# A change to a kernel

A Trainium2 kernel in raw Bass. Each change is traced through the code before it is run; then its result is given, and at the end why.

## The inputs

From the reference program:

~~~python
D_MODEL = 1024
BATCH = 1
SEQ = 256
DEPTH = 2
N_CONV_LAYERS = DEPTH // 2
N_MLA_LAYERS = DEPTH - N_CONV_LAYERS
CONV_WIDTH = 3
V_HEAD_DIM = 128
N_HEADS = D_MODEL // V_HEAD_DIM
QK_NOPE_DIM = 128
QK_ROPE_DIM = 64
KV_LORA_RANK = D_MODEL // 4
Q_LORA_RANK = 3 * D_MODEL // 8
D_FF = -(-8 * D_MODEL // (3 * 256)) * 256
ROPE_THETA = 10000.0
RMS_EPS = 1e-6
Q_BLOCK = 128
DEPTH_2 = 1
EPS = 1e-6
GRID_W = 64
D_MIX = D_MODEL
GLA_HEADS = 4
GLA_DK = 64
GLA_DV = 128
GLA_KEY_WIDTH = GLA_HEADS * GLA_DK
GLA_WIDTH = GLA_HEADS * GLA_DV
GLA_GATE_RANK = 16
GLA_GATE_NORM = 16.0
GLA_CHUNK = 64
ATT_HEADS = 8
ATT_KV_HEADS = 2
ATT_HEAD_DIM = 64
ATT_WIDTH = ATT_HEADS * ATT_HEAD_DIM
ATT_KV_WIDTH = ATT_KV_HEADS * ATT_HEAD_DIM
N_GROUPS = 8
EXPERTS_PER_GROUP = 8
N_EXPERTS = N_GROUPS * EXPERTS_PER_GROUP
TOP_K = 2
D_EXPERT = 512
MOE_BLOCK = 128
D_IN = 2336
_drawn_inputs = setup_inputs
def setup_inputs(seed=0):
    out = dict(first_inputs(seed))
    for name, value in second_inputs(seed + 1).items():
        if name != "x":
            out[name + "_2"] = value
    return out
def setup_inputs(seed=0):
    import zlib
    import numpy as np
    out = dict(_drawn_inputs(seed))
    spreads = {}
    factors = {'conv_ffn_norm_g': 3.571,
     'kv_norm_g': 6.471,
     'kv_latent_norm_g': 5.748,
     'mla_norm_g': 8.0,
     'mla_q_norm_g': 8.0,
     'mla_ffn_norm_g': 3.34,
     'gla_up_fwd_bias_2': 3.766,
     'gla_up_bwd_bias_2': 4.036,
     'gla_out_gain_2': 4.461,
     'q_norm_gain_2': 3.543,
     'k_norm_gain_2': 4.444,
     'att_out_gain_2': 4.831,
     'norm2_gain_2': 2.947,
     'b_group_2': 8.0,
     'b_expert_2': 7.219,
     'final_gain_2': 2.826}
    for name, (base, spread) in spreads.items():
        noise = np.random.default_rng([zlib.crc32(name.encode()), seed]).standard_normal(out[name].shape)
        drawn = base * np.exp(spread * noise) if base else spread * noise
        out[name] = __import__('jax').numpy.asarray(drawn.astype(out[name].dtype))
    for name, factor in factors.items():
        out[name] = (out[name] * factor).astype(out[name].dtype)
    return out
~~~

## The kernel

This version passes the check below. Parts that the changes do not touch are left out, as marked.

~~~python
import concourse.bass as bass
from concourse import mybir
import numpy as np
F32 = mybir.dt.float32
F32R = mybir.dt.float32r
I32 = mybir.dt.int32
U32 = mybir.dt.uint32
ALU = mybir.AluOpType
ACT = mybir.ActivationFunctionType
AX = mybir.AxisListType.X
P = 128
T = 256
TT = T // P
D = 1024
KD = D // P
EPS = 1e-6
DFF = 2816
JC = D // 256
# ... lines 19 to 27 left out
AH, AKV, AD = 8, 2, 64
NG, EPG = 8, 8
NE = NG * EPG
DE = 512
CAP = 32
QUAD = P // CAP
# ... lines 34 to 73 left out
        at, n = CONST[name]
# ... lines 75 to 87 left out
    for tt in range(TT):
# ... lines 89 to 91 left out
        at = CONST["ax_cos"][0] + 32 * tt
        c[:, at:at + 32] = np.cos(ang)
        at = CONST["ax_sin"][0] + 32 * tt
# ... lines 95 to 99 left out
def program(nc, a, consts_d, out):
    sems, chained = {}, {}
    def s(name):
        name = chained.get(name, name)
        if name not in sems:
            sems[name] = nc.alloc_semaphore(name)
        return sems[name]
    stages = {}
    for kind, runs in (
            ("acc", [(t, 2) for t in ("cv", "ffn1", "mla", "ffn2", "mix")]),
# ... lines 110 to 116 stand in the diff
            ("T", [("cv", 4), ("ffn1", 4), ("mla", 4), ("ffn2", 4), ("n1", 4), ("n2", 4)]),
            ("hi", [("cvx", 4), ("ffn1x", 4), ("mlaq", 4), ("mlax", 4), ("cq", 2), ("cl", 1), ("ffn2x", 4), ("n1x", 4), ("og", 2),
                    ("mo", 2)]),
            ("lo", [("cvx", 4), ("ffn1x", 4), ("mlaq", 4), ("mlax", 4), ("cq", 2), ("cl", 1), ("ffn2x", 4), ("n1x", 4), ("og", 2),
                    ("mo", 2)]),
            ("h", [("cv", 3), ("ffn1", 3), ("mla", 3), ("ffn2", 3), ("mix", 3)])):
# ... lines 123 to 134 left out
    def mark(name, n):
        sem, base = stages.get(name, (name, 0))
        return s(sem), base + n
# ... lines 138 to 147 left out
    h = sb("h", [P, TT, D])
    x_slots = sb("x_slots", [P, 4, UNIT])
    at = nc.lookup_mloc(x_slots).addr
# ... lines 151 to 155 left out
    small = sb("small", [P, 256])
    WORK = 14336
    work = sb("work", [P, WORK])
    ps = nc.alloc_psum_tensor("ps", [P, 8, 512], F32)
    def const(name):
        at, n = CONST[name]
        return cst[:, at:at + n]
    ident = const("ident")
    def col(name, i=0):
        return pcol[:, ROWS[name] + i:ROWS[name] + i + 1]
    def wk(at, n):
        assert at + n <= WORK
        return work[:, at:at + n]
    def bank(b, n=512, at=0):
        return ps[:, b, at:at + n]
    def num(u, i=None):
        return u if i is None else i * RAW + u
    def load(sp, u, unit, i=None):
        src, n = unit
        if u >= RAW:
            sp.wait_ge(s("raw_read"), num(u - RAW + 1, i))
        sp.dma_start(raw[:, u % RAW, 0:n], src).then_inc(s(f"raw_full{u % RAW}"), 16)
    def split_hi(act, u, n, i=None):
# ... lines 179 to 182 left out
        act.activation(w_split[:, u % SPLIT, 0, 0:n], raw[:, u % RAW, 0:n], ACT.Copy).then_inc(s("hi_done"), 1)
# ... lines 184 to 189 left out
        at = slice(n * half, n * half + n)
        dve.wait_ge(s("hi_done"), u + 1)
        return dve.tensor_tensor(w_split[:, u % SPLIT, 1, at], raw[:, u % RAW, at], w_split[:, u % SPLIT, 0, at].bitcast(F32), ALU.subtract)
    def first_hi(act):
        half = UNIT // 2
        act.wait_ge(s("first_half"), 16)
        act.activation(w_split[:, 0, 0, 0:half], raw[:, 0, 0:half], ACT.Copy).then_inc(s("first_hi"), 1)
        act.wait_ge(s("raw_full0"), 16)
        act.activation(w_split[:, 0, 0, half:UNIT], raw[:, 0, half:UNIT], ACT.Copy).then_inc(s("hi_done"), 1)
    def first_lo(dve):
        half = UNIT // 2
# ... lines 201 to 234 left out
    def by_token(pe, u, outs, x, chunks, k, c, n, first, last_unit, cols=None, i=None, between=None, ready=None, tiles=range(TT)):
        unit_ready(pe, u, i)
        hi, lo = weights(u, k, c)
        for tt in tiles:
            for part in range(len(outs[tt])):
                for q, ch in enumerate(chunks):
                    if ready is not None and tt == 0 and part == 0 and q % 2 == 0:
                        pe.wait_ge(*mark(ready, ch // 2 + 1))
                    cs = slice(part * n, part * n + n) if cols is None else cols
                    last = passes(pe, outs[tt][part], x[0][:, ch, tt * P:(tt + 1) * P], x[1][:, ch, tt * P:(tt + 1) * P],
                                  hi[:, q, cs], lo[:, q, cs], first and q == 0, last_unit and q == len(chunks) - 1)
                if between is not None and (tt, part) in ((0, 1), (1, 0)):
# ... lines 247 to 253 left out
    def clear_acc(pe, prev=None):
        if prev is not None:
            pe.wait_ge(*mark(f"{prev}_h", 3))
        for tt in range(TT):
            for part in range(2):
                pe.matmul(ACC[tt][part][:, 0:P], zeros[:, :], zeros[:, :], start=True, stop=False, skip_group_check=True)
# ... lines 260 to 301 left out
    SQ = (2048, 8448)
    def square(act, tag, q, tt):
# ... lines 304 to 307 left out
        act.activation(wk(SQ[tag == "n2"], D), x, ACT.Square, accum_out=small[:, tt:tt + 1]).then_inc(s("all_ssq"), 1)
    def norm_act(act, tag, after):
        for tt in range(TT):
            act.wait_ge(*after(tt))
            square(act, tag, tt, tt)
    def tile_rstd_pool(pool, tag, q, tt):
        pool.wait_ge(*mark(f"{tag}_mean", q + 1))
        pool.tensor_tensor(small[:, 4 + tt:5 + tt], small[:, 2 + tt:3 + tt], const("half")[:, 0:1], ALU.pow).then_inc(s("all_rstd"), 1)
    def norm_pool(pool, tag):
        for tt in range(TT):
            tile_rstd_pool(pool, tag, tt, tt)
    def tile_rstd_dve(dve, tag, q, tt):
        dve.wait_ge(*mark(f"{tag}_ssq", q + 1))
        dve.tensor_scalar(small[:, 2 + tt:3 + tt], small[:, tt:tt + 1], 1.0 / D, EPS, ALU.mult, ALU.add).then_inc(s("all_mean"), 1)
        dve.wait_ge(*mark(f"{tag}_rstd", q + 1))
    def normed_rows(dve, tt):
        dve.tensor_scalar(wk(XN + tt * D, D), h[:, tt, :], small[:, 4 + tt:5 + tt], None, ALU.mult).then_inc(s("all_xn"), 1)
    def norm_dve(dve, tag):
        for tt in range(TT):
# ... lines 327 to 329 left out
        for tt in range(TT):
# ... lines 331 to 349 left out
    def add_sums(dve, units_done, prev, split=None):
        for q in range(3):
# ... lines 352 to 361 left out
            dve.tensor_tensor(h[:, tt, at:at + n], h[:, tt, at:at + n], src, ALU.add).then_inc(s("all_h"), 1)
    def both_rstd_dve(dve, tag):
        dve.wait_ge(*mark(f"{tag}_ssq", 2))
        dve.tensor_scalar(small[:, 2:4], small[:, 0:2], 1.0 / D, EPS, ALU.mult, ALU.add).then_inc(s("all_mean"), 1)
        dve.wait_ge(*mark(f"{tag}_rstd", 1))
    def both_rstd_pool(pool, tag, at=4):
        pool.wait_ge(*mark(f"{tag}_mean", 1))
        pool.tensor_tensor(small[:, at:at + 2], small[:, 2:4], const("half")[:, 0:1].broadcast_to([P, 2]), ALU.pow).then_inc(s("all_rstd"), 1)
# ... lines 370 to 372 left out
        for tt in range(TT):
# ... lines 374 to 377 left out
        for tt in range(TT):
# ... lines 379 to 412 left out
    def parameter_columns(pe, part, b):
# ... lines 414 to 418 left out
        pe.transpose(bank(b, n), work[0:n, ROW_AT + P * part:ROW_AT + P * part + P], ident[0:n, 0:n]).then_inc(s("pcol_T"), 1)
# ... lines 420 to 453 left out
        last = by_token(pe, u, ACC, (aT_hi[:, j % 2], aT_lo[:, j % 2]), [0, 1], 2, D, 512, False, j == JC - 1,
                        between=first_rows(pe, "cv", "ffn1") if j == JC - 1 else None)
        last.then_inc(s("used"), 1)
    def conv_act(act):
# ... lines 458 to 463 left out
        for j in range(JC):
# ... lines 465 to 474 left out
            act.activation(wk(CV, 512), bank(conv_bank(j, 0)), ACT.Copy).then_inc(s("cv_c"), 1)
# ... lines 476 to 547 left out
        prev, after = (("cv", "mla"), ("mla", "n1"))[n - 1]
# ... lines 549 to 638 left out
    def rstd_dve(dve, tag, groups, at, n):
        for first, count, width in groups:
            last = dve.tensor_scalar(small[:, at + first - groups[0][0]:at + first - groups[0][0] + count],
                                     small[:, first:first + count], 1.0 / width, EPS, ALU.mult, ALU.add)
        last.then_inc(s("all_mean"), 1)
        dve.wait_ge(*mark(f"{tag}_rstd", 1))
    def rstd_pool(pool, tag, at, n):
        pool.wait_ge(*mark(f"{tag}_mean", 1))
        pool.tensor_tensor(small[:, at + n:at + 2 * n], small[:, at:at + n],
                           const("half")[:, 0:1].broadcast_to([P, n]), ALU.pow).then_inc(s("all_rstd"), 1)
# ... lines 649 to 654 left out
    SCALE = (NOPE + ROPE) ** -0.5
    cos_p = lambda tt: wk(ROT + 32 * tt, 32)
    sin_p = lambda tt: wk(ROT + 64 + 32 * tt, 32)
    def rope_tables_dve(dve):
# ... lines 659 to 663 left out
        for tt in range(TT):
# ... lines 665 to 675 left out
        dve.tensor_scalar(ang, ang, -1.0, float(np.pi / 2), ALU.mult, ALU.add).then_inc(s("angles"), 1)
# ... lines 677 to 796 left out
        for tt in range(TT):
# ... lines 798 to 829 left out
    def mla_act(act):
# ... lines 831 to 836 left out
        def latent_squares(units, b, n, at):
# ... lines 838 to 841 left out
            last.then_inc(s("all_ssq"), 1)
# ... lines 843 to 851 left out
        def queries_read(unit, q, b):
            act.wait_ge(s("used"), unit + 1)
            act.activation(wk(QN + 512 * q, 512), bank(b), ACT.Copy).then_inc(s("qn_read"), 1)
        def keys_read(q, b):
            act.wait_ge(s("keys"), q + 1)
            act.activation(wk(KN + 1024 * q, 1024), ps[:, b:b + 2, :].rearrange("p b n -> p (b n)"), ACT.Copy).then_inc(s("kn_read"), 1)
        def rotated_read(half, b):
            act.wait_ge(s("qpe_T"), half + 1)
            act.activation(wk(QPT + 512 * half, 512), bank(b), ACT.Copy).then_inc(s("qpt"), 1)
        def head(t):
            if t < HEADS:
# ... lines 863 to 866 left out
                for tt, (c0, n) in enumerate(((0, P), (P, T))):
                    last = act.activation(wk(PB + 384 * (t % 2) + c0, n), wk(SM + 384 * (t % 2) + c0, n), ACT.Exp,
                                          bias=small[:, m + 2 + tt:m + 3 + tt], scale=SCALE, accum_out=small[:, m + 4 + tt:m + 5 + tt])
                last.then_inc(s("exps"), 1)
            if 1 <= t <= HEADS:
# ... lines 872 to 875 left out
                act.activation(wk(PT + 384 * (v % 2), 384), bank(2, 384), ACT.Copy).then_inc(s("pt_read"), 1)
            if t >= 2:
                v = t - 2
                act.wait_ge(s("att"), v + 1)
                act.activation(xT_hi[:, v, :], bank(3, T, T * (v % 2)), ACT.Copy).then_inc(s("at_hi"), 1)
# ... lines 881 to 884 left out
        act.activation(wk(KPT, T), bank(3, T), ACT.Copy).then_inc(s("kpt"), 1)
# ... lines 886 to 908 left out
    def mla_dve(dve):
# ... lines 910 to 918 left out
        for tt in range(TT):
# ... lines 920 to 927 left out
        for tt in range(TT):
# ... lines 929 to 933 left out
        for tt in range(TT):
# ... lines 935 to 947 left out
        def head(t):
            if t < HEADS:
# ... lines 950 to 954 left out
                dve.tensor_tensor(sm, bank(t % 2, 384), const("causal"), ALU.add).then_inc(s("sc_read"), 1)
# ... lines 956 to 996 left out
    def end1_dve(dve):
# ... lines 998 to 1001 left out
        dve.tensor_scalar(small[:, 2:4], small[:, 0:2], 1.0 / D, EPS, ALU.mult, ALU.add).then_inc(s("all_mean"), 1)
        for tt in range(TT):
            dve.tensor_tensor(h[:, tt, :], h[:, tt, :], wk(GROW, D), ALU.mult).then_inc(s("gained"), 1)
# ... lines 1005 to 1008 left out
        dve.tensor_scalar(small[:, 22:24], small[:, 20:22], 1.0 / D, EPS, ALU.mult, ALU.add).then_inc(s("all_mean"), 1)
        for tt in range(TT):
# ... lines 1011 to 1014 left out
    def end1_act(act):
# ... lines 1016 to 1019 left out
        for tt in range(TT):
            act.wait_ge(s("gained"), tt + 1)
            act.activation(wk(D * tt, D), h[:, tt, :], ACT.Square, accum_out=small[:, 6 + tt:7 + tt]).then_inc(s("all_ssq"), 1)
    def end1_pool(pool):
        both_rstd_pool(pool, "end1")
        pool.wait_ge(*mark("n1_mean", 1))
        pool.tensor_tensor(small[:, 24:26], small[:, 22:24], const("half")[:, 0:1].broadcast_to([P, 2]), ALU.pow).then_inc(s("all_rstd"), 1)
# ... lines 1027 to 1075 left out
        for tt in range(TT):
# ... lines 1077 to 1120 left out
        for tt in range(TT):
# ... lines 1122 to 1149 left out
    def win_act(act):
# ... lines 1151 to 1155 left out
        for tt in range(TT):
# ... lines 1157 to 1171 left out
        act_step(act, act.activation(blk(5), blk(3), ACT.Exp, scale=-1.0))
        act.activation(blk(3), blk(5), ACT.Ln, bias=1.0).then_inc(s("softplus"), 1)
# ... lines 1174 to 1176 left out
        for tt in range(TT):
# ... lines 1178 to 1183 left out
        act.activation(wk(KT, T), bank(2, T), ACT.Copy).then_inc(s("akt"), 1)
        act.wait_ge(*mark("d1d3", 1))
        act.activation(blk(4), blk(2), ACT.Exp).then_inc(s("e"), 1)
        act.activation(blk(6), blk(2), ACT.Exp, scale=-1.0).then_inc(s("e"), 1)
# ... lines 1188 to 1191 left out
        for tt in range(TT):
# ... lines 1193 to 1196 left out
    def qk_squares_dve(dve):
        parts = [(A[5], 0, 1024), (A[6], 1024, 256)]
        dve.wait_ge(*mark("qk_read", 1))
        for at, first, n in parts:
# ... lines 1201 to 1203 left out
        for at, first, n in parts:
# ... lines 1205 to 1207 left out
        dve.tensor_scalar(small[:, 170:190], small[:, 88:108], 1.0 / AD, EPS, ALU.mult, ALU.add).then_inc(s("all_mean"), 1)
# ... lines 1209 to 1230 left out
        for tt in range(TT):
# ... lines 1232 to 1236 left out
        for tt in range(TT):
# ... lines 1238 to 1343 left out
        for tt in range(TT):
# ... lines 1345 to 1355 left out
    def gqa_pe(pe):
# ... lines 1357 to 1399 left out
        def w_out(q):
            by_token(pe, U_WOUT + q, ACC, xT, [2 * q, 2 * q + 1], 2, D, 512, q == 0, q == 3,
                     between=first_rows(pe, "mix", "n2") if q == 3 else None).then_inc(s("used"), 1)
# ... lines 1403 to 1415 left out
    def gqa_act(act):
        for t in range(AH + 1):
            if t < AH:
# ... lines 1419 to 1422 left out
                for tt in range(TT):
                    last = act.activation(xw(PB2 + 512 * (t % 2) + T * tt, T), bank(t % 2, T, T * tt), ACT.Exp,
                                          bias=small[:, m + tt:m + tt + 1], scale=AD ** -0.5,
                                          accum_out=small[:, m + 2 + tt:m + 3 + tt])
                last.then_inc(s("aexps"), 1)
            if t >= 1:
# ... lines 1429 to 1432 left out
                act.activation(xw(PT2 + 512 * (v % 2), 512), bank(P_BANK), ACT.Copy).then_inc(s("apt_read"), 1)
            if t == 1:
                act.wait_ge(*mark("kl_T", 1))
                act.activation(blk(6), ps[:, 4:6, :].rearrange("p b n -> p (b n)"), ACT.Copy).then_inc(s("klt"), 1)
                ahead_hi(act, U_WIN + 8)
            if t == 3:
                act.wait_ge(*mark("past", 1))
                act.activation(blk(0), ps[:, 6:8, :].rearrange("p b n -> p (b n)"), ACT.Copy).then_inc(s("past_read"), 1)
            if t == 4:
                act.wait_ge(*mark("osum", 1))
                for q in range(8):
                    last = act.activation(wk(A[2] + P * q, P), wk(OSUM + P * q, P), ACT.Square, accum_out=small[:, 64 + q:65 + q])
                last.then_inc(s("all_ssq"), 1)
# ... lines 1446 to 1449 left out
        for tt in range(TT):
            last = act.activation(wk(A[2] + 512 * tt, 512), xw(OA + 512 * tt, 512), ACT.Square, accum_out=small[:, 164 + tt:165 + tt])
        last.then_inc(s("all_ssq"), 1)
        operand_act(act, "mo", "on_T", [(ON_BANK, 2), (ON_BANK + 1, 2)], lambda k: col("att_out", k), xT, first=4)
    def gqa_dve(dve):
        def weighted(half):
            dve.wait_ge(s("aatt"), 4 * half + 4)
            sums = small[:, 128 + 16 * half:144 + 16 * half].rearrange("p (h c) -> p h c", c=4)[:, :, 2:4]
            inv = small[:, 112 + 8 * half:120 + 8 * half].rearrange("p (h c) -> p h c", c=2)
            dve_step(dve, dve.reciprocal(inv, sums))
# ... lines 1460 to 1464 left out
        for t in range(AH):
# ... lines 1466 to 1479 left out
            if t == 5:
                weighted(0)
                dve.wait_ge(*mark("g_ssq", 1))
                dve.tensor_scalar(small[:, 72:80], small[:, 64:72], 1.0 / DV, EPS, ALU.mult, ALU.add).then_inc(s("all_mean"), 1)
# ... lines 1484 to 1494 left out
        for tt in range(TT):
# ... lines 1496 to 1501 left out
    AA, GATE, RANK, TMP = 7840, 7968, 8096, 8240
    TSEL = 7168
    GU, SI, AT, YS, ST = 8448, 8704, 8832, 9088, 9600
    N2 = 248
    BLK = D // QUAD
    xstat = [wk(XSTAT + 1024 * b, 1024).rearrange("p (k m) -> p k m", m=P) for b in range(3)]
    astat = [wk(AT + 128 * b, 128).rearrange("p (c j m) -> p c j m", c=2, m=CAP) for b in range(2)]
    RANK_BANK, COUNT_BANK = 3, 2
    def sums(tt):
        return ps[:, 4:8, BLK * tt:BLK * tt + BLK]
    def by_part(x):
        return x.rearrange("p (j n) -> p j n", j=QUAD)
    def residual(pe, parts):
        for j in parts:
            for tt in range(TT):
                pe.matmul(bank(4 + j, BLK, BLK * tt), ident, h[:, tt, BLK * j:BLK * j + BLK], start=tt == 0, stop=True, skip_group_check=True)
    def router_pe(pe):
        other_rows(pe, "mix", "n2")
        for tt in range(TT):
            for k in range(KD):
# ... lines 1522 to 1532 left out
        pe.matmul(bank(RANK_BANK, NE), const("before"), a0, start=True, stop=True, skip_group_check=True)
        pe.matmul(bank(RANK_BANK, NE, NE), const("ones"), a0, start=True, stop=False, skip_group_check=True)
        pe.matmul(bank(RANK_BANK, NE, NE), const("before"), a1, start=False, stop=True, skip_group_check=True).then_inc(s("ranks"), 1)
        pe.matmul(bank(COUNT_BANK, NE), const("ones"), a0, start=True, stop=False, skip_group_check=True)
        pe.matmul(bank(COUNT_BANK, NE), const("ones"), a1, start=False, stop=True, skip_group_check=True).then_inc(s("ranks"), 1)
        keep_busy(pe, 6, 1)
    def router_act(act):
        squares_act(act, "mix", "n2", 0)
        for b in (0, 2):
            act.wait_ge(*mark("n2_T", b + 1))
            for q in range(2):
                last = act.activation(wk(XT2 + 512 * b + T * q, T), bank(b, T, T * q), ACT.Copy, scale=col("norm2", 2 * b + q))
            last.then_inc(s("xt2_act"), 1)
        squares_act(act, "mix", "n2", 1)
        act.wait_ge(s("gmax"), 1)
        for tt in range(TT):
            m = 40 * tt
            act.activation(wk(TMP + 16 * tt, NG), wk(LG + 72 * tt, NG), ACT.Exp, bias=small[:, m + 8:m + 9],
                           accum_out=small[:, m + 9:m + 10]).then_inc(s("gsum"), 1)
        act.wait_ge(s("vdiff"), 1)
        for tt in range(TT):
            m = 40 * tt
            act.activation(small[:, m + 31:m + 32], small[:, m + 30:m + 31], ACT.Exp).then_inc(s("vexp"), 1)
    def router_dve(dve):
# ... lines 1557 to 1562 left out
        both_rstd_dve(dve, "n2")
        dve.wait_ge(s("rlogits"), 1)
        iota = const("iota")
# ... lines 1566 to 1574 left out
        each(lambda tt: dve.scalar_tensor_tensor(lg[:, tt, :], bank(4 + tt, NG + NE), small[:, N2 + tt:N2 + tt + 1], rowp[:, 128:200],
                                                 ALU.mult, ALU.add))
# ... lines 1577 to 1582 left out
        for tt in tiles:
# ... lines 1584 to 1586 left out
        dve_step(dve, dve.tensor_reduce(el, wk(EM, 128).rearrange("p (j g) -> p j g", g=NG), AX, ALU.add))
# ... lines 1588 to 1590 left out
        dve_step(dve, dve.scalar_tensor_tensor(by_tile(28, 2), by_tile(24).broadcast_to([P, TT, 2]), float(EPG), by_tile(26, 2),
                                               ALU.mult, ALU.add))
# ... lines 1593 to 1596 left out
        dve.tensor_tensor(chosen.rearrange("p (t n) -> p t n", t=TT), ones[:, :, 0, :], ones[:, :, 1, :], ALU.add)\
# ... lines 1598 to 1601 left out
        dve_step(dve, dve.scalar_tensor_tensor(wk(RANK, 128), bank(RANK_BANK, 128), 1.0, chosen, ALU.add, ALU.mult))
    def by_tile(at, n=1):
        return small[:, 0:80].rearrange("p (t c) -> p t c", c=40)[:, :, at:at + n]
    def choices_dve(dve):
        dve.wait_ge(s("gsum"), 2)
        dve.wait_ge(s("vexp"), 2)
        dve_step(dve, dve.tensor_scalar(by_tile(32), by_tile(31), 1.0, None, ALU.add))
# ... lines 1609 to 1612 left out
        for tt in range(TT):
            last = dve.tensor_scalar(wk(GATE + NE * tt, NE), wk(ONE + 128 * tt, NE), by_tile(36)[:, tt, :], None, ALU.mult)
        dve_step(dve, last)
        for tt in range(TT):
            last = dve.scalar_tensor_tensor(wk(GATE + NE * tt, NE), wk(ONE + 128 * tt + NE, NE), by_tile(37)[:, tt, :],
                                            wk(GATE + NE * tt, NE), ALU.mult, ALU.add)
# ... lines 1619 to 1625 left out
        dve_step(dve, dve.tensor_reduce(small[:, 140:141], small[:, 131:131 + more], AX, ALU.add))
        dve_step(dve, dve.tensor_scalar(small[:, 141:142], small[:, 140:141], 1.0, None, ALU.add))
        dve.tensor_copy(rounds_i[:, :], small[:, 141:142]).then_inc(s("rounds"), 1)
# ... lines 1629 to 1631 left out
    def rounds(eng, one_round):
        n = one_round(0)
        with eng.If(n > 1):
            with eng.Fori(1, n) as r:
                one_round(r)
        return n
    QUADS = NE // QUAD
    FIRST_STEP, LOOP = 2, 20
    LOOPS = (NE - FIRST_STEP) // LOOP
    DOUBLES = 3 * NE
# ... lines 1642 to 1647 left out
    assert LOOP_DOUBLES % SLOTS == 0 and LOOP % QUAD == 0 and LOOP // QUAD == 5
    assert LOOPS * LOOP + FIRST_STEP == NE - 2
    def expert_loop(eng, r, step):
        with eng.Fori(0, LOOPS) as i:
            for q in range(FIRST_STEP, FIRST_STEP + LOOP):
                step(i * LOOP + q, r * NE + i * LOOP + q, r * QUADS + i * (LOOP // QUAD) + q // QUAD, q, True, (r, i))
    def one_step(step, r, e, more):
        i = LOOPS if e >= FIRST_STEP else 0
        step(e, r * NE + e, r * QUADS + e // QUAD, e - i * LOOP, more, (r, i))
# ... lines 1657 to 1669 left out
        at = RAW + 2 * ((U_WOUT + 1 + k - 6) % SPLIT)
# ... lines 1671 to 1673 left out
    def turn_of(at, d):
        r, i = at
        k = place(d)
        return r * len(range(k, DOUBLES - 1, SLOTS)) + i * (LOOP_DOUBLES // SLOTS) + ((d if d < KEPT else d - 1) // SLOTS + 1)
    def doubles_before(at, d):
        r, i = at
        return r * DOUBLES + i * LOOP_DOUBLES + d
    def moe_sp(sp):
        def first_free(k):
            if k in (0, 1, 5):
                sp.wait_ge(s("raw_read"), U_MOE - RAW + 2 * (0, 1, 5).index(k) + 2)
            elif k in (2, 3):
                sp.wait_ge(*mark("osum", 1))
            elif k == 4:
                sp.wait_ge(*mark("on_T", 2))
            else:
                sp.wait_ge(s("used"), U_WOUT + 2 + k - 6 if k < 9 else U_MOE)
        def whole(d, at):
            sp.dma_start(slot_of(d), a["moe_units"][bass.ds(at, 1)].rearrange("a p (u n) -> p (a u) n", u=2))\
                .then_inc(s("moe_kept") if d == KEPT else landed(d), 16)
        def one_round(r):
            if not isinstance(r, int):
                sp.wait_ge(s("combined"), r + 1)
            if isinstance(r, int):
                whole(KEPT, KEPT)
            for k in range(SLOTS):
                if isinstance(r, int):
                    first_free(k)
                whole(k if k < KEPT else k + 1, k if k < KEPT else k + 1)
            for k in range(SLOTS):
                sp.wait_ge(s("moe_read"), r * DOUBLES + (k + 1 if k < KEPT else k + 2))
                whole(SLOTS + k + 1, SLOTS + k + 1)
            with sp.Fori(2, (DOUBLES - 1) // SLOTS) as i:
                for k in range(SLOTS):
                    sp.wait_ge(s("moe_read"), r * DOUBLES + i * SLOTS + (k - SLOTS + 2))
                    whole(SLOTS + k + 1, i * SLOTS + (k + 1))
            sp.wait_ge(s("moe_read"), r * DOUBLES + (DOUBLES - 1 - SLOTS + 1))
            for half, sem in ((0, landed(DOUBLES - 1)), (1, s("moe_last"))):
                sp.dma_start(slot_of(DOUBLES - 1)[:, half, :], a["moe_units"][DOUBLES - 1, :, UNIT * half:UNIT * half + UNIT]).then_inc(sem, 16)
            if isinstance(r, int):
                sp.wait_ge(s("rounds"), 1)
                return round_count(sp)
        rounds(sp, one_round)
    def moe_pe(pe):
        pe.sem_inc(s("combined"), 1)
# ... lines 1719 to 1724 left out
        def up_like(at, d, b, x, lane, half):
            w = double(at, d).rearrange("p u (k s c) -> p (u k) s c", k=2, s=2)
            for k in range(4):
                for j in range(QUAD):
                    last = pe.matmul(ps[CAP * j:CAP * j + CAP, b, 0:BLK], x[:, 4 * half + k, CAP * lane:CAP * lane + CAP],
                                     w[:, k, j // 2, BLK * (j % 2):BLK * (j % 2) + BLK], start=half == k == 0, stop=half == 1 and k == 3,
                                     skip_group_check=True)
            last.then_inc(s("moe_read"), 1)
        def down_part(w, ks, b, par):
            for k in ks:
                for j in range(QUAD):
                    last = pe.matmul(ps[CAP * j:CAP * j + CAP, b, 0:BLK], astat[par][:, k % 2, k // 2, :], w[:, k, BLK * j:BLK * j + BLK],
                                     start=k == 0, stop=k == 3, skip_group_check=True)
            return last
        def down(at, d, b, par):
            w = double(at, d).rearrange("p u (k c) -> p (u k) c", k=2)
            down_part(w, range(4), b, par).then_inc(s("moe_read"), 1)
# ... lines 1742 to 1755 left out
                last = pe.transpose(bank(b, P, 2 * P + P * tt), wk(TSEL + 256 * par + P * tt, P), ident)
            last.then_inc(s("gu_T"), 1)
        def combine(par, final=False):
            for tt in range(TT):
                for j in range(QUAD):
                    rows = slice(CAP * j, CAP * j + CAP)
# ... lines 1762 to 1769 stand in the diff
            if lane == 0:
                pe.wait_ge(s("xa"), quad + 1)
            up_like(at, d, par, x, lane, 0)
            pe.wait_ge(s("y_out"), E)
            turn(E - 1, 1 - par, T_BANK)
            if q >= FIRST_STEP:
# ... lines 1776 to 1785 left out
        def one_round(r):
            g, quad = r * NE, r * QUADS
            gather(quad, 0, X_BANK)
            gather(quad, 1, 1)
            pe.wait_ge(s("xa"), quad + 1)
            up_like((r, 0), 0, 0, xstat[0], 0, 0)
            pe.wait_ge(s("xd"), quad + 1)
            up_like((r, 0), 1, 0, xstat[0], 0, 1)
            one_step(step, r, 1, True)
            expert_loop(pe, r, step)
            n = None
            if isinstance(r, int):
                pe.wait_ge(s("rounds"), 1)
                n = round_count(pe)
            one_step(step, r, NE - 2, False)
            at, q = (r, LOOPS), NE - 1 - LOOPS * LOOP
            d = 3 * q - 1
            x = x_buffer(q // QUAD)
            up_like(at, d, 1, x, QUAD - 1, 0)
            pe.wait_ge(s("y_out"), g + (NE - 1))
            turn(g + (NE - 2), 0, T_BANK)
            combine(1)
            up_like(at, d + 1, 1, x, QUAD - 1, 1)
            pe.wait_ge(s("a_mul"), g + (NE - 1))
            turn(g + (NE - 1), 1, X_BANK)
            down(at, d + 2, T_BANK, 0)
            pe.wait_ge(s("a_mul"), g + NE)
            w = double(at, d + 3).rearrange("p u (k c) -> p (u k) c", k=2)
            down_part(w, range(2), 0, 1)
            pe.wait_ge(s("y_out"), g + NE)
            combine(0)
            pe.wait_ge(s("moe_last"), r * 16 + 16)
            down_part(w, range(2, 4), 0, 1).then_inc(s("moe_read"), 1)
            pe.wait_ge(s("y_out"), g + (NE + 1))
            combine(1, True)
            return n
        rounds(pe, one_round)
    def moe_act(act):
        act.activation(small[:, 250:251], cst[:, 0:1], ACT.Silu)
        act.sem_inc(s("y_out"), 1)
        def x_half(quad, buf):
            act.wait_ge(s("x_first"), quad + 1)
            for k in range(4):
                last = act.activation(buf[:, k, :], bank(X_BANK, P, P * k), ACT.Copy, scale=col("norm2", k))
            last.then_inc(s("xa"), 1)
        def gu_out(at, d, par):
            act.wait_ge(s("moe_read"), doubles_before(at, d + 2))
            act.activation(wk(GU, BLK), bank(par, BLK), ACT.Copy).then_inc(s("gu_read"), 1)
        def turned(E, par, b):
            act.wait_ge(s("gu_T"), E + 1)
            act.activation(wk(ST + 256 * par, 256), bank(b, 256, 256), ACT.Copy)
            act.activation(wk(SI, 128).rearrange("p (c j m) -> p c j m", c=2, j=2),
                           bank(b, 256).rearrange("p (c s j m) -> p c s j m", c=2, s=2, j=2)[:, :, 0, :, :], ACT.Silu).then_inc(s("si"), 1)
        def y_out(at, d, par, b):
            act.wait_ge(s("moe_read"), doubles_before(at, d + 1))
            act.activation(wk(YS + BLK * par, BLK), bank(b, BLK), ACT.Copy).then_inc(s("y_out"), 1)
        def step(e, E, quad, q, more, at):
            d, par, lane = 3 * q - 1, q % 2, q % QUAD
            turned(E - 1, 1 - par, T_BANK)
            gu_out(at, d, par)
            if more and lane == 2:
                x_half(quad + 1, x_buffer(q // QUAD + 1))
            y_out(at, d + 2, 1 - par, T_BANK)
        def one_round(r):
            g = r * NE
            x_half(r * QUADS, xstat[0])
            gu_out((r, 0), 0, 0)
            one_step(step, r, 1, True)
            expert_loop(act, r, step)
            n = None
            if isinstance(r, int):
                act.wait_ge(s("rounds"), 1)
                n = round_count(act)
            one_step(step, r, NE - 2, False)
            at, q = (r, LOOPS), NE - 1 - LOOPS * LOOP
            d = 3 * q - 1
            turned(g + (NE - 2), 0, T_BANK)
# ... lines 1863 to 1871 stand in the diff
            if isinstance(e, int):
                return wk(at + NE * tt + e, n)
            return work[:, bass.ds(e + (at + NE * tt), n)]
        def select(e, quad):
            for tt in range(TT):
                chosen = dve.tensor_tensor(sel[:, tt, :].rearrange("p (j m) -> p j m", j=QUAD),
                                           const("iota")[:, None, 1:CAP + 1].broadcast_to([P, QUAD, CAP]),
                                           column(RANK, e, tt, QUAD)[:, :, None].broadcast_to([P, QUAD, CAP]), ALU.is_equal)
# ... lines 1880 to 1884 left out
        def places(e, par):
            for tt in range(TT):
                last = dve.tensor_scalar(wk(TSEL + 256 * par + P * tt, P).rearrange("p (j m) -> p j m", j=QUAD),
                                         const("iota")[:, None, 1:CAP + 1].broadcast_to([P, QUAD, CAP]), column(RANK, e, tt), column(GATE, e, tt),
# ... lines 1889 to 1898 left out
        def step(e, E, quad, q, more, at):
            par, lane = q % 2, q % QUAD
# ... lines 1901 to 1904 left out
            if more and lane == 3:
                x_half(quad + 1, x_buffer(q // QUAD + 1), X_BANK)
        def one_round(r):
            g, quad = r * NE, r * QUADS
            select(0, quad)
            x_half(quad, xstat[0], 1)
            if isinstance(r, int):
                choices_dve(dve)
            places(0, 0)
            one_step(step, r, 1, True)
            expert_loop(dve, r, step)
            n = None
            if isinstance(r, int):
                dve.wait_ge(s("rounds"), 1)
                n = round_count(dve)
            one_step(step, r, NE - 2, False)
            a_mul(g + (NE - 2), 0, T_BANK)
            places(NE - 1, 1)
            a_mul(g + (NE - 1), 1, X_BANK)
# ... lines 1924 to 1947 stand in the diff
    rowp = sb("rowp", [P, 2 * AD + NG + NE])
    pos_i = sb("pos_i", [P, TT], I32)
    top_i = sb("top_i", [P, 32], U32)
    frow_at = nc.lookup_mloc(rb).addr
    spare = sb("spare", [P, (frow_at + 4 * D - nc.lookup_mloc(top_i).addr - 128) // 4])
    frow = nc.alloc_sbuf_tensor_at("frow", [P, D], F32, offset=frow_at)
    with nc.Block() as block:
# ... lines 1955 to 1963 left out
        def _(sp):
            for tt in range(TT):
                sp.dma_start(h[:, tt, :], a["x"][0, P * tt:P * tt + P, :]).then_inc(s(f"h_loaded{tt}"), 16)
            first, half = conv_unit(CONV_ORDER[0], 0)[0], UNIT // 2
            sp.dma_start(raw[:, 0, 0:half], first[:, 0:half]).then_inc(s("first_half"), 16)
            sp.dma_start(raw[:, 0, half:UNIT], first[:, half:UNIT]).then_inc(s("raw_full0"), 16)
            sp.dma_start(cst[:, N_EYE:NCONST], consts_d[:, N_EYE:NCONST]).then_inc(s("consts_loaded"), 16)
            for j in range(JC):
                u = conv_first_unit(j)
                for q in range(1 if j == 0 else 0, 3):
                    load(sp, u + q, conv_unit(CONV_ORDER[q], j))
                if j:
                    load(sp, u + 3, conv_unit(3, j - 1))
            load(sp, U_CONV + N_CONV - 1, conv_unit(3, JC - 1))
            for base, n, units, first in ((U_FFN1, 1, mla_units, U_MLA), (U_FFN2, 2, win_units + wout_units, U_WIN)):
                for q in range(2):
                    load(sp, base + q, ffn_unit(n, q, 0))
                with sp.Fori(0, (JF - 1) // 2) as i:
                    for q in range(2):
                        j = i * 2 + (1 + q)
                        load(sp, base + 2 + 3 * q, ffn_unit(n, 0, j), i)
                        load(sp, base + 3 + 3 * q, ffn_unit(n, 1, j), i)
                        load(sp, base + 4 + 3 * q, ffn_unit(n, 2, i * 2 + q), i)
                load(sp, base + N_FFN - 1, ffn_unit(n, 2, JF - 1))
# ... lines 1988 to 1997 stand in the diff
            pool.wait_ge(s("ident_loaded"), 16)
            norm_pool(pool, "cv")
            pool.wait_ge(s("consts_loaded"), 16)
            load_rows(pool, OTHER_ROWS)
            with nc.allow_non_contiguous_dma(reason="256 words"):
                pool.dma_start(pos_i[:, :], a["positions"][0].rearrange("(t p) -> p t", p=P)).then_inc(s("params"), 16)
# ... lines 2004 to 2016 left out
            pool.dma_start(wk(GROW, D), a["final_norm_g"][None, :].broadcast_to([P, D])).then_inc(s("grow"), 16)
# ... lines 2018 to 2025 left out
            both_rstd_pool(pool, "n2", N2)
            pool.wait_ge(s("choices"), 1)
            pool.dma_start(frow[:, :], a["final_gain_2"][None, :].broadcast_to([P, D])).then_inc(s("rows_loaded"), 16)
# ... lines 2029 to 2042 left out
        def _(dve):
            conv_dve(dve)
            ffn_dve(dve, 1, U_FFN1, lambda k: col("ffn1_norm", k), "cv")
            mla_dve(dve)
            ffn_dve(dve, 2, U_FFN2, lambda k: col("ffn2_norm", k), "mla")
# ... lines 2048 to 2055 stand in the diff
            parameter_columns(pe, 0, 7)
            pe.wait_ge(s("zeros"), 1)
            keep_busy(pe, 4, 4)
            conv_pe(pe)
            ffn_pe(pe, 1, U_FFN1)
            mla_pe(pe)
# ... lines 2062 to 2065 left out
def columns(w, starts, width):
    return np.stack([w[:, c:c + width].reshape(-1, P, width).transpose(1, 0, 2).reshape(P, -1) for c in starts])
# ... lines 2068 to 2071 left out
def packed_weights(v):
# ... lines 2073 to 2075 left out
    out["conv_units"] = in_turn(*(columns(w, [kind * D + c for c in every(D, 256)], 256) for kind in range(3)),
                                rows(v["conv_w_out"][0], every(D, 256), 256))
# ... lines 2078 to 2081 left out
    out["dq_units"] = rows(v["mla_w_dq"][0], every(D, 512), 512)
    out["dkv_units"] = rows(v["w_dkv"], every(D, 512), 512)
    out["uq_units"] = columns(v["mla_w_uq"][0], every(1536, 384), 384)
    out["ukv_units"] = columns(v["w_ukv"], every(2048, 1024), 1024)
    out["wo_units"] = rows(v["mla_w_o"][0], every(D, 256), 256)
# ... lines 2087 to 2089 left out
    out["wout_units"] = rows(v["w_out_2"][0], every(D, 256), 256)
    up = np.stack([v[name][0].reshape(NE, 4, 2, P, DE).transpose(0, 1, 3, 2, 4) for name in ("w_gate_2", "w_up_2")], axis=4)
    up = up.reshape(NE, 2, 2, P, UNIT).transpose(0, 1, 3, 2, 4).reshape(NE, 2, P, 2 * UNIT)
    down = v["w_down_2"][0].reshape(NE, 4, P, D).transpose(0, 2, 1, 3).reshape(NE, P, 2 * UNIT)
# ... lines 2094 to 2106 left out
def kernel(**inputs):
# ... lines 2108 to 2119 left out
    out = nc.dram_tensor("out_0", (1, T, D), F32, kind="ExternalOutput").ap()
# ... lines 2121 to 2123 left out
~~~

## The check

Each version is built for the chip and then run in the instruction-level simulator with its race detector on. The run must end, and the outputs must be finite and agree with the reference within bounds. A version can fail by a data race, a semaphore race, a deadlock, NaN or inf, wrong values, a read of memory that it has not written, or a refusal by the build. The simulator fills memory that was never written with NaN and refuses most reads of bytes that still belong to an earlier tile. The race detector takes semaphore waits and drains, with what follows from them, as order. Queue order serves between TensorE's matmuls and transposes, except in the row-tile case below; on another engine it does not order a compute instruction's write after an earlier compute instruction's read, whatever the distance. It also counts as data races, when nothing orders them, two engines on one PSUM bank and 32-partition quadrant, reads included; two matmuls from different row tiles of one tiling mode into one bank and quadrant; and two Pool instructions in which different Q7 cores both read or both write the same 16 partitions, the cores being counted from each operand's start partition. A wait on an engine's compute instruction covers its earlier compute instructions. Most reads of SBUF or PSUM bytes last written under another tensor's name are refused, padding included.

## Change 1, to the kernel above

~~~diff
--- before.py
+++ after.py
@@ -110,7 +110,7 @@
             ("ssq", [("cv", 2), ("ffn1", 2), ("mla", 2), ("latq", 1), ("latkv", 1), ("ffn2", 2), ("end1", 2), ("n1", 2), ("g", 1), ("a", 1),
                      ("n2", 2), ("end", 2)]),
             ("mean", [("cv", 2), ("ffn1", 1), ("mla", 1), ("latq", 1), ("latkv", 1), ("ffn2", 1), ("end1", 1), ("n1", 1), ("qkn", 1), ("g", 1),
-                      ("a", 1), ("n2", 1), ("end", 2)]),
+                      ("a", 1), ("n2", 1)]),
             ("rstd", [("cv", 2), ("ffn1", 1), ("mla", 1), ("latq", 1), ("latkv", 1), ("ffn2", 1), ("end1", 1), ("n1", 1), ("qkn", 1), ("g", 1),
                       ("a", 1), ("n2", 1), ("end", 2)]),
             ("xn", [("cv", 2)]),
@@ -1762,8 +1762,8 @@
                     at = ST + 256 * par + P * tt
                     last = pe.matmul(bank(4 + j, BLK, BLK * tt), work[rows, at:at + P], work[rows, YS + BLK * par:YS + BLK * par + BLK],
                                      start=False, stop=True, skip_group_check=True)
-            if final:
-                last.then_inc(s("combined"), 1)
+                if final:
+                    last.then_inc(s(("tile_sums", "combined")[tt]), 1)
         def step(e, E, quad, q, more, at):
             d, par, lane = 3 * q - 1, q % 2, q % QUAD
             x = x_buffer(q // QUAD)
@@ -1863,9 +1863,17 @@
             gu_out(at, d, 1)
             turned(g + (NE - 1), 1, X_BANK)
             y_out(at, d + 2, 0, T_BANK)
-            y_out(at, d + 3, 1, 0)
             return n
-        return rounds(act, one_round)
+        def last_out(done):
+            act.wait_ge(s("moe_read"), done * DOUBLES)
+            act.activation(wk(YS + BLK, BLK), bank(0, BLK), ACT.Copy).then_inc(s("y_out"), 1)
+        n = one_round(0)
+        with act.If(n > 1):
+            with act.Fori(1, n) as r:
+                last_out(r)
+                one_round(r)
+        last_out(n)
+        return n
     def moe_dve(dve):
         gain2 = pcol[:, ROWS["norm2"] + 4:ROWS["norm2"] + 8]
         def column(at, e, tt, n=1):
@@ -1924,24 +1932,30 @@
             dve.tensor_scalar(wk(RANK, 2 * NE), wk(RANK, 2 * NE), -float(CAP), None, ALU.add).then_inc(s("next_ranks"), 1)
             dve.wait_ge(s("next_ranks"), r + 1)
             return n
-        rounds(dve, one_round)
+        return rounds(dve, one_round)
+    HALF = D // 2
     def end_act(act, n):
-        act.wait_ge(s("combined"), n + 1)
-        for tt in range(TT):
+        for tt in range(TT):
+            act.wait_ge(s(("tile_sums", "combined")[tt]), n + tt)
             act.activation(by_part(wk(SQ[0], D)), sums(tt), ACT.Square, scale=1.0 / 32, accum_out=small[:, tt:tt + 1]).then_inc(s("all_ssq"), 1)
-            act.wait_ge(*mark("end_ssq", tt + 1))
-            act.activation(small[:, 2 + tt:3 + tt], small[:, tt:tt + 1], ACT.Copy, bias=EPS).then_inc(s("all_mean"), 1)
+        act.wait_ge(*mark("end_rstd", TT))
+        act.wait_ge(s("gained_out"), TT)
+        act.activation(h[:, 1, HALF:D], h[:, 1, HALF:D], ACT.Copy, scale=small[:, 5:6]).then_inc(s("result_act"), 1)
+        act.wait_ge(s("result_act"), 1)
+        act.dma_start(out[0, P:T, HALF:D], h[:, 1, HALF:D]).then_inc(s("stored"), 16)
     def end_pool(pool):
         for tt in range(TT):
-            pool.wait_ge(*mark("end_mean", tt + 1))
-            pool.tensor_tensor(small[:, 4 + tt:5 + tt], small[:, 2 + tt:3 + tt], const("half")[:, 0:1], ALU.pow).then_inc(s("all_rstd"), 1)
-    def end_dve(dve):
+            pool.wait_ge(*mark("end_ssq", tt + 1))
+            pool.tensor_scalar(small[:, 4 + tt:5 + tt], small[:, tt:tt + 1], EPS, -0.5, ALU.add, ALU.pow).then_inc(s("all_rstd"), 1)
+    def end_dve(dve, n):
         dve.wait_ge(s("rows_loaded"), 16)
-        dve.wait_ge(*mark("end_ssq", TT))
-        for tt in range(TT):
+        for tt in range(TT):
+            dve.wait_ge(s(("tile_sums", "combined")[tt]), n + tt)
+            dve.tensor_tensor(by_part(h[:, tt, :]), sums(tt), by_part(frow[:, :]), ALU.mult).then_inc(s("gained_out"), 1)
+        for tt, width in ((0, D), (1, HALF)):
+            dve.wait_ge(s("gained_out"), tt + 1)
             dve.wait_ge(*mark("end_rstd", tt + 1))
-            dve.scalar_tensor_tensor(by_part(h[:, tt, :]), sums(tt), small[:, 4 + tt:5 + tt], by_part(frow[:, :]), ALU.mult, ALU.mult)\
-                .then_inc(s("result"), 1)
+            dve.tensor_scalar(h[:, tt, 0:width], h[:, tt, 0:width], small[:, 4 + tt:5 + tt], None, ALU.mult).then_inc(s("result"), 1)
     rounds_i = sb("rounds_i", [P, 1], I32)
     rb = sb("rb", [P, T])
     up = sb("up", [16, 2, 256])
@@ -1988,10 +2002,10 @@
                 for q, unit in enumerate(units):
                     load(sp, first + q, unit)
             moe_sp(sp)
-            for tt in range(TT):
+            for tt, width in ((0, D), (1, HALF)):
                 sp.wait_ge(s("result"), tt + 1)
-                sp.dma_start(out[0, P * tt:P * tt + P, :], h[:, tt, :]).then_inc(s("stored"), 16)
-            sp.wait_ge(s("stored"), 32)
+                sp.dma_start(out[0, P * tt:P * tt + P, 0:width], h[:, tt, 0:width]).then_inc(s("stored"), 16)
+            sp.wait_ge(s("stored"), 48)
         @block.gpsimd
         def _(pool):
             pool.memset(zeros[:, :].bitcast(F32), 0.0).then_inc(s("zeros"), 1)
@@ -2048,8 +2062,7 @@
             end1_dve(dve)
             win_dve(dve)
             router_dve(dve)
-            moe_dve(dve)
-            end_dve(dve)
+            end_dve(dve, moe_dve(dve))
         @block.tensor
         def _(pe):
             pe.wait_ge(s("ident_loaded"), 16)
~~~

### Trace

1. The hunks in order.
- The stage table drops `("end", 2)` from `mean`. Only the names behind `all_mean` change.
- `combine(..., final)` moves the increment inside the `tt` loop: `tile_sums` after tile 0, `combined` after tile 1. PSUM banks 4 to 7.
- `moe_act` moves the last `y_out` of a round into `last_out(done)`, called at the head of each later round and once after all rounds. It touches `YS + BLK`, bank 0, `moe_read` and `y_out`.
- `moe_dve` returns the round count.
- `end_act` squares each tile on its own wait, loses the mean step, and gains a scaling of `h[:, 1, HALF:D]` and a store.
- `end_pool` computes `(ssq + EPS) ** -0.5` directly.
- `end_dve` multiplies sums by `frow` into `h` on `tile_sums`/`combined`, then scales.
- SP stores tile 0 whole and half of tile 1, then waits for `stored` at 48.
- The call becomes `end_dve(dve, moe_dve(dve))`.

2. Does any reader still use the removed stage? `mark("end_mean", ...)` occurred in `end_pool`, and that line is deleted. `end` stood last in its list, so the bases of the other tags do not move. Nothing is left waiting on it.

3. The counts of `combined` and `tile_sums`. `pe.sem_inc(s("combined"), 1)` gives 1 at the start, and each round adds 1 by `combine(1, True)`. After n rounds `combined` is n + 1 and `tile_sums`, which has no start increment, is n. The waits ask `n + tt` with `("tile_sums", "combined")[tt]`: n for tile 0 and n + 1 for tile 1. With n = 1 these are 1 and 2, with n = 3 they are 3 and 4. Both can be met, and not before the last round. SP's `combined >= r + 1` keeps its meaning.

4. Can moving the last `y_out` deadlock? Old form: `y_out(at, d + 3, 1, 0)` with at = (r, 3), q = 63 - 60 = 3, d = 8, waiting for `moe_read` at r*192 + 3*60 + 12 = 192(r + 1). New form for round 0: `last_out(1)` if n > 1, or `last_out(n)` with n = 1, waiting for 192. PE makes that 192nd increment in `down_part(w, range(2, 4), 0, 1).then_inc(s("moe_read"), 1)`, before its wait on `y_out` at g + 65. ACT's increment then arrives. For n = 3 the calls are `last_out(1)`, `last_out(2)`, `last_out(3)`, one per round, each before that round's successor. The destination `YS + BLK` and bank 0 are those of `par = 1, b = 0`. No cycle appears, and the bytes are the same as before.

5. What does PE do after the first new increment? In the final combine the order is: tt = 0, j = 0..3, writes to `bank(4 + j, BLK, 0)`, then `tile_sums`; then tt = 1, j = 0..3, writes to `bank(4 + j, BLK, BLK)`. BLK is 1024 / 4 = 256, so both tiles lie in the same four 2 KiB banks: columns 0 to 255 and 256 to 511. All 128 partitions are written, so all four quadrants of each bank are touched.

6. Who reads those banks at that point? `end_act` waits for `tile_sums >= n` and then issues `act.activation(by_part(wk(SQ[0], D)), sums(tt), ACT.Square, ...)` with tt = 0. `sums(0)` is `ps[:, 4:8, 0:256]`. Is this ordered against PE's tile 1 matmuls? The only semaphore ACT has waited on is incremented by the last tile 0 matmul, and PE waits for nothing between tile 0 and tile 1. The columns are disjoint, but the banks and quadrants are equal. The Trainium skill's page "PSUM — Partial Sum Buffer" says that a collision goes by bank and quadrant, whatever the address. Nothing orders this pair, so the check counts it as a race.

7. The same question for VectorE. `end_dve` waits for `rows_loaded`, then `tile_sums >= n`, then runs `dve.tensor_tensor(by_part(h[:, tt, :]), sums(tt), by_part(frow[:, :]), ALU.mult)`. That reads banks 4 to 7 while PE's tile 1 matmuls may write them. The pair is unordered as well.

8. ACT against DVE. The old `end_dve` had `dve.wait_ge(*mark("end_ssq", TT))` before its first `sums` read, which put both of ACT's reads first. That wait is deleted. The new DVE waits before the two multiplies are `rows_loaded`, `tile_sums` and `combined`; ACT waits for the same two sums semaphores. With tt = 0 and with tt = 1 both engines read `ps[:, 4:8, ...]` after the same increment with no wait on each other. The PSUM page counts a ScalarE read against a VectorE read in one bank and quadrant as a collision too. Even the tile 1 reads, where PE has finished, are therefore unordered.

9. The remaining places, in short. `pool.tensor_scalar` reads `small[:, tt]` after `end_ssq` tt + 1 and writes `small[:, 4 + tt]`, all in SBUF, so no PSUM access by Pool arises. The value is right: Square with scale 1/32 sums x²/1024, and adding EPS before the power -0.5 gives the reciprocal root. A `h` write by DVE follows residual's read of `h` on PE, which is covered by the later `tile_sums` increment on PE.

10. Is the split of `h[:, 1, :]` ordered? DVE takes columns 0 to 511 and waits for `gained_out >= 2` and `end_rstd` 2. ACT takes 512 to 1023 after `gained_out >= TT` and `end_rstd` TT. The halves are disjoint. ACT waits for its own `result_act` before its DMA. `stored` gets 16 from each of three DMAs, so 48 is reachable only when all have landed.

11. Two Square instructions now write `SQ[0]` with no wait on the first one between them. They are both writes by ACT in its strict FIFO. Whether the detector objects to that pair is a lesser point beside steps 6 to 8.

12. Weighing. Values, counts and termination hold up. The faults are unordered accesses to banks 4 to 7: PE's tile 1 writes against ACT's and DVE's tile 0 reads, and ACT's reads against DVE's. They come from the missing order itself and hold for any round count. The forecast is a data race by PSUM bank conflict, met first at tile 0's reads after `tile_sums`.

Verdict before the run: it fails with a data race (chance of passing: 3 in 100).

### Result

The version was refused by the build.

~~~text
AssertionError: tensor_scalar on nc.gpsimd: op0=add and op1=pow must each be one of bypass, add, subtract, mult, max, min, is_equal, is_gt, is_ge, is_le, is_lt, the Pool engine's TENSOR_SCALAR op set (neuron-cc: NCC_IXCG966 "Instruction engine check failed (Pool)"; a bit-vector op pair is a Vector-engine-only form there, NCC_IBIR766). not_equal and the bit-vector ops run on nc.vector.tensor_scalar; divide, pow, mod and abs_max on neither engine's tensor_scalar
  line 2134, in kernel: program(nc, aps, consts_d, out)
  line 2009, in program: @block.gpsimd
  line 2043, in _: end_pool(pool)
  line 1949, in end_pool: pool.tensor_scalar(small[:, 4 + tt:5 + tt], small[:, tt:tt + 1], EPS, -0.5, ALU.add, ALU.pow).then_inc(s("all_rstd"), 1)
~~~

## Trying a fix

The build refuses `end_pool`: `pool.tensor_scalar(..., EPS, -0.5, ALU.add, ALU.pow)` has op1=pow, outside Pool's TENSOR_SCALAR set. The change set this off by folding the mean step into it. Step 9 checked only the value. The repair needs add, which that set holds, then the `tensor_tensor` power that the kernel already uses on Pool, with a wait between. VectorE offers no `tensor_scalar` pow either. No other printed line pairs `tensor_scalar` with pow.

The refusal hides the races of steps 6 to 8. `tile_sums` frees banks 4 to 7 too early, and VectorE's wait on `end_ssq` is gone. Both squares must follow `combined`, and VectorE must follow both. Step 11's two writes of `SQ[0]` also lost their wait, restored by `end_ssq` at `tt`.

~~~diff
--- before.py
+++ after.py
@@ -1763,6 +1763,6 @@
                     last = pe.matmul(bank(4 + j, BLK, BLK * tt), work[rows, at:at + P], work[rows, YS + BLK * par:YS + BLK * par + BLK],
                                      start=False, stop=True, skip_group_check=True)
-                if final:
-                    last.then_inc(s(("tile_sums", "combined")[tt]), 1)
+            if final:
+                last.then_inc(s("combined"), 1)
         def step(e, E, quad, q, more, at):
             d, par, lane = 3 * q - 1, q % 2, q % QUAD
@@ -1937,5 +1937,6 @@
     def end_act(act, n):
         for tt in range(TT):
-            act.wait_ge(s(("tile_sums", "combined")[tt]), n + tt)
+            act.wait_ge(s("combined"), n + 1)
+            act.wait_ge(*mark("end_ssq", tt))
             act.activation(by_part(wk(SQ[0], D)), sums(tt), ACT.Square, scale=1.0 / 32, accum_out=small[:, tt:tt + 1]).then_inc(s("all_ssq"), 1)
         act.wait_ge(*mark("end_rstd", TT))
@@ -1947,9 +1948,11 @@
         for tt in range(TT):
             pool.wait_ge(*mark("end_ssq", tt + 1))
-            pool.tensor_scalar(small[:, 4 + tt:5 + tt], small[:, tt:tt + 1], EPS, -0.5, ALU.add, ALU.pow).then_inc(s("all_rstd"), 1)
+            pool.tensor_scalar(small[:, 2 + tt:3 + tt], small[:, tt:tt + 1], EPS, None, ALU.add).then_inc(s("eps_added"), 1)
+            pool.wait_ge(s("eps_added"), tt + 1)
+            pool.tensor_tensor(small[:, 4 + tt:5 + tt], small[:, 2 + tt:3 + tt], const("half")[:, 0:1], ALU.pow).then_inc(s("all_rstd"), 1)
     def end_dve(dve, n):
         dve.wait_ge(s("rows_loaded"), 16)
         for tt in range(TT):
-            dve.wait_ge(s(("tile_sums", "combined")[tt]), n + tt)
+            dve.wait_ge(*mark("end_ssq", TT))
             dve.tensor_tensor(by_part(h[:, tt, :]), sums(tt), by_part(frow[:, :]), ALU.mult).then_inc(s("gained_out"), 1)
         for tt, width in ((0, D), (1, HALF)):
~~~

Pool now issues an add and a `tensor_tensor` power, forms the build accepts. Banks 4 to 7 pass from PE to ACT by `combined`, then to VectorE by `end_ssq` at 2, so no two engines meet there. The early signal goes; the split scaling and stores, the direct rstd and `last_out` stay. `eps_added` takes the place of `tile_sums` in the semaphore count. The remaining risk is `last_out` or a left-out line, which weighs little. Chance of passing: 84 in 100.

The patched version passed the check.

The run confirms that the build accepts the split on Pool and that the check finds no race; the patched version was not run on a chip. The patch cures the fault. No run tested the `SQ[0]` wait or the bank order alone. "Both squares must follow `combined`, and VectorE must follow both" is too strong: any order that keeps two engines from meeting in one bank and quadrant would do. "Step 9 checked only the value" is too narrow, since that step also placed the operands in SBUF. Of the direct rstd, only its whole computation on Pool stays: the one instruction became two with a wait between. Tile 0's early start and the overlap of squares with multiplies are given up. `EPS` could also return to ScalarE's `ACT.Copy`.

## Why change 1 failed

The deciding rule is the builder's: on Pool, each op of a `tensor_scalar` has to belong to a fixed set, whatever its operands or values. The assertion is raised while the program is being built, so no instruction is simulated. Before the change, ScalarE added `EPS` in an `ACT.Copy` with a bias, and Pool took only the power, as a `tensor_tensor` with `const("half")`.

On a chip. The build refuses this version, so no program exists and nothing reaches a chip.

The trace in hindsight. Step 9 went wrong. It took up `pool.tensor_scalar`, noted that its operands lie in SBUF, and found the value right. It assumed without a check that Pool takes `ALU.pow` as the second op. The printed kernel held a warning: every printed reciprocal root on Pool is a `tensor_tensor` with `const("half")` as exponent, with the `EPS` addition done beforehand on another engine, although one `tensor_scalar` would have been shorter.

Steps 6 to 8 follow from the printed waits and the check's rule on banks and quadrants. They likely describe real races on banks 4 to 7, but no run showed them, since the refusal comes first and the patched version mended them in the same try. Step 12 ranked the race first without considering that a refusal by the build comes before any race. Step 11 left its pair of writes to `SQ[0]` unsettled. The patched version puts a wait between them, so its pass does not settle whether the detector objects.

To carry over. When a change brings an ALU op into a `tensor_scalar`, fused or alone, check that op against the set allowed for that instruction on that engine. By the message, `pow` is refused in a `tensor_scalar` on Pool and on VectorE, while the kernel's `tensor_tensor` form is accepted on Pool.
